# A change to a kernel

A Trainium2 kernel in raw Bass. Each change is traced through the code before it is run; then its result is given, and at the end why.

## The inputs

From the reference program:

~~~python
D_MODEL = 1024
BATCH = 1
SEQ = 256
DEPTH = 2
PLE_DIM = 256
MLA_HEADS = 8
MLA_NOPE = 64
MLA_ROPE = 32
MLA_V = 64
MLA_QK = MLA_NOPE + MLA_ROPE
MLA_Q_LORA = 384
MLA_KV_LORA = 128
ROPE_THETA = 10000.0
Q_BLOCK = 128
FNET_GROUPS = 4
GQA_Q_HEADS = 8
GQA_KV_HEADS = 2
GQA_GROUP = GQA_Q_HEADS // GQA_KV_HEADS
GQA_HEAD_DIM = 64
WINDOW = 128
WIN_BLOCK = 128
FFN_DIM = -(-8 * D_MODEL // (3 * 256)) * 256
RMS_EPS = 1e-6
IN_SPLITS = (MLA_Q_LORA, MLA_KV_LORA, MLA_ROPE,
             GQA_Q_HEADS * GQA_HEAD_DIM, GQA_KV_HEADS * GQA_HEAD_DIM, GQA_KV_HEADS * GQA_HEAD_DIM,
             D_MODEL, D_MODEL, D_MODEL)
IN_COLS = sum(IN_SPLITS)
N_HEADS = 16
HEAD_DIM = 64
ATTN_DIM = N_HEADS * HEAD_DIM
ROT_DIM = HEAD_DIM // 4
ROPE_THETA_2 = 500000.0
D_FF = 2816
FFN_RESIDUAL_WEIGHT = 0.5
N_A_LAYERS = DEPTH // 2
N_B_LAYERS = DEPTH - N_A_LAYERS
DILATION_PAIRS = ((128, 1), (512, 4), (2048, 16))
MOBA_BLOCK = 256
MOBA_TOPK = 3
MOBA_Q_CHUNK = 32
def setup_inputs(seed=0):
    out = dict(first_inputs(seed))
    for name, value in second_inputs(seed + 1).items():
        if name != "x":
            out[name + "_2"] = value
    return out
def setup_inputs(seed=0):
    import zlib
    import numpy as np
    out = dict(_drawn_inputs(seed))
    spreads = {}
    factors = {'mla_q_norm': 3.635,
     'gqa_sink': 5.743,
     'ffn1_norm_2': 8.0,
     'mix_norm_2': 8.0,
     'ffn2_norm_2': 8.0,
     'kv_norm_2': 8.0,
     'final_norm_2': 2.727}
    for name, (base, spread) in spreads.items():
        noise = np.random.default_rng([zlib.crc32(name.encode()), seed]).standard_normal(out[name].shape)
        drawn = base * np.exp(spread * noise) if base else spread * noise
        out[name] = __import__('jax').numpy.asarray(drawn.astype(out[name].dtype))
    for name, factor in factors.items():
        out[name] = (out[name] * factor).astype(out[name].dtype)
    return out
~~~

## The kernel

This version passes the check below. Parts that the changes do not touch are left out, as marked.

~~~python
import math
from collections import namedtuple
from contextlib import ExitStack
import numpy as np
import concourse.bass as bass
from concourse import mybir
P = 128
S = 256
T = S // P
D = 1024
DT = D // P
DEPTH = 2
# ... lines 13 to 19 left out
G_HD, G_KV = 64, 2
THETA1 = 10000.0
FGROUPS = 4
FW = D // FGROUPS
# ... lines 24 to 34 left out
SLOTS = 3
UW = 2048
NYQ = FW // 2
FCOLS = FW + 2
# ... lines 39 to 47 left out
U_Z, U_UQ, U_UKV, U_DFT = 0, 6, 8, 9
# ... lines 49 to 56 left out
HF_Z, HF_UQ, HF_UKV, HF_F, HF_GB, HF_BB, HF_GA, HF_BA, HF_GC, HF_BC, HF_OUT, HF_PROJ, HF_DOWN, HF_PG = (
# ... lines 58 to 74 left out
CLASSES = {
# ... lines 76 to 86 left out
PER_LAYER = dict(
    landed=32 * UNITS1 // SLOTS, hi=UNITS1, lo=UNITS1,
    half_done=len(HALF1), turn_done=len(TURN1), score_done=2 * H1, gu_done=2 * NCH, pair_done=H1,
    half_hi=3 * FGROUPS, mirror_hi=FGROUPS, mirror_lo=FGROUPS, turn_hi=TURN_HI1.count("1"), pair_hi=H1,
# ... lines 91 to 101 left out
def unit_ends():
# ... lines 103 to 108 left out
    def wide(units, hf):
# ... lines 110 to 119 left out
    one += [("half_done", HF_F + 3 * FGROUPS)]
    for c in range(4):
        one += [*plain(1), ("half_done", HF_GB + 2 * c + 2)]
    for units, hf in ((4, HF_GA), (2, HF_BA), (4, HF_GC), (2, HF_BC),
                      (4, HF_OUT), (1, HF_PROJ)):
        one += wide(units, hf)
    one += ffn(0, HF_DOWN) + wide(4, HF_PG)
    assert len(one) == UNITS1
    per_layer, used = used, 0
    def values(hf):
        return [*wide(2, hf), *wide(2, hf + 2)]
    two = ffn(0, 0) + wide(4, 2) + wide(4, 4) + values(6) + wide(4, 10)
    two += ffn(2 * NCH, 12) + wide(4, 14) + ffn(4 * NCH, 16)
    two += wide(4, 18) + values(20) + wide(4, 24) + ffn(6 * NCH, 26)
    return one, two, per_layer
ENDS1, ENDS2, PER_LAYER["used"] = unit_ends()
class Ready:
    def __init__(self, before=None, amid=None, rest=None, seam=False, rows_first=(), in_parts=None, part_there=None):
        self.before = before or (lambda t, kt: None)
        self.amid = amid or (lambda t, kt: None)
        self.rest = rest or (lambda t, kt: None)
# ... lines 141 to 146 left out
class Place:
# ... lines 148 to 150 left out
    def at(self, name, n):
        key = {"landed": "landed", "gain_in": "gain_in"}.get(name.rstrip("0123456789"), name)
        per = PER_LAYER[key]
        if self.layer is None:
            v = DEPTH * per + n
        elif n >= 0:
            v = self.layer * per + n
        else:
            assert DEPTH == 2
            v = self.layer * (per + n)
        if self.chunk is not None:
            v = v + self.chunk * PER_CHUNK[key]
        return v if key in BY_DMA else v + BASE
    def read(self, cls, k):
        one, two = CLASSES[cls]
        if self.layer is None and k >= 0:
            return two[k], f"{cls}_read_{two[k]}", two[: k + 1].count(two[k])
# ... lines 168 to 182 left out
def two_blocks(nc, A, out):
    ctx = ExitStack()
    with ctx:
# ... lines 186 to 195 left out
        both = sb("act", [P, DT, 2, S], F32R)
# ... lines 197 to 225 left out
        with block1:
# ... lines 227 to 230 left out
            four_hi = b1("four_hi", [P, DT, S], F32R)
            xg = under("xg", [P, T, D])
            four_lo = b1("four_lo", [P, DT, S], F32R)
# ... lines 234 to 240 left out
            fa_hi = b1("fa_hi", [P, T, 2 * FW], F32R)
            fa_lo = b1("fa_lo", [P, T, 2 * FW], F32R)
# ... lines 243 to 261 left out
            o2_lo = b2("o2_lo", [P, DT, S], F32R)
        ps = ctx.enter_context(nc.psum_tensor("ps", [P, 8, 512], F32))
        hq = h[:, 0:T * H1 * QK].rearrange("p (t h c) -> p t h c", t=T, h=H1)
        ht = h[:, :].rearrange("p (t n) -> p t n", t=T)
        junk = prob[:, :, :, :].rearrange("p a t n -> p (a t n)")
        flat_alibi = alibi[:, :, :, :].rearrange("p a t n -> p (a t n)")
        late_products = 4 * T * (H1 // 2) * (ROPE // 2)
        dist_at = alibi[:, :, :, :].rearrange("p a t n -> p (a t n)")
# ... lines 270 to 275 stand in the diff
                    flat[:, 2 * S:4 * S].rearrange("p (j n) -> p j n", j=CH // P))
        sems = {}
        def sem(name):
            if name not in sems:
                sems[name] = ctx.enter_context(nc.semaphore(name))
            return sems[name]
        counted = [sem(name) for name in PER_LAYER if name not in BY_DMA]
        landed = [sem(f"landed{s}") for s in range(SLOTS)]
# ... lines 284 to 286 left out
        s_parts = sem("parts")
# ... lines 288 to 301 left out
        def u_view(buf, u, kts, cols):
            return buf[:, u % SLOTS, 0:kts * cols].rearrange("p (k n) -> p k n", k=kts)
        def unit_words(u):
# ... lines 305 to 309 left out
            return {U_UKV: 1024, U_DFT: 2 * 3 * FCOLS}.get(u, UW)
        @blk.sync
        def _(sp):
            w = Place()
            def load(u, parts):
                sp.wait_ge(sem("lo"), w.at("lo", u - SLOTS + 1))
                assert len(parts) == 2
                for dst, src in parts:
# ... lines 318 to 321 left out
            def wide(u, name, li, k0, n0=0):
                v = u_view(raw, u, 2, D)
                load(u, [(v[:, k:k + 1, :], block(name, li, k0 + k, 1, n0, D)) for k in range(2)])
            def ffn_units(u, names, li):
                wg, wu, wd = names
                def gu(u, k0, n0):
                    v = raw[:, u % SLOTS, :].rearrange("p (k g n) -> p k g n", k=4, g=2)
                    parts = []
                    for g, name in enumerate((wg, wu)):
                        src = A[name][bass.ds(li, 1), k0 * P:(k0 + 4) * P, bass.ds(n0, CH)]
                        parts.append((v[:, :, g, :], src.rearrange("a (k p) n -> p (a k) n", p=P)))
                    load(u, parts)
                def down(u, row0):
                    v = u_view(raw, u, 2, D)
                    parts = []
                    for k in range(2):
                        src = A[wd][bass.ds(li, 1), bass.ds(row0 + k * P, P), :]
                        parts.append((v[:, k, :], src.rearrange("a p n -> p (a n)")))
                    load(u, parts)
# ... lines 341 to 357 left out
            with sp.Fori(0, DEPTH) as li:
# ... lines 359 to 371 left out
                v = u_view(raw, U_DFT, 2, 3 * FCOLS)
                load(U_DFT, [(v[:, k, :], A["dft"][k * P:(k + 1) * P, :]) for k in range(2)])
# ... lines 374 to 379 left out
                for u0, g0, br, name, tiles in ((U_GATE_A, 0, U_BR_A, "w_branch_a", 4),
                                                (U_GATE_C, 2, U_BR_C, "w_branch_c", 4)):
                    for j in range(4):
                        wide(u0 + j, "w_in", li, 2 * j, Z_SMALL + g0 * D)
                    for j in range(tiles // 2):
                        wide(br + j, name, li, 2 * j)
                for j in range(4):
                    wide(U_OUT + j, "w_out", li, 2 * j)
                wide(U_PROJ, "w_ple_proj", li, 0)
                ffn_units(U_FFN, ("w_ffn_gate", "w_ffn_up", "w_ffn_down"), li)
                for j in range(4):
                    wide(U_PGATE + j, "w_ple_gate", li, 2 * j)
# ... lines 392 to 397 left out
            for n in range(2):
                for j in range(4):
                    wide(u + j, "a_w_qkv_2", 0, 2 * j, n * D)
# ... lines 401 to 406 left out
            for j in range(4):
                wide(u + j, "a_w_o_2", 0, 2 * j)
# ... lines 409 to 419 left out
            for j in range(4):
                wide(u + j, "b_w_q_2", 0, 2 * j)
# ... lines 422 to 425 left out
            for j in range(4):
                wide(u + 8 + j, "b_w_o_2", 0, 2 * j)
# ... lines 428 to 436 left out
        def _(pe):
# ... lines 438 to 451 left out
            def product(parts, start, stop, weights_lo=None, amid=None, rows_lo=None, rows_first=False, half=None):
                def by_lo_weights(last_pass):
                    if weights_lo is not None:
                        weights_lo()
                    for i, (outs, hi, lo, whs, wls) in enumerate(parts):
                        if amid is not None:
                            amid(i)
                        for o, a in zip(outs, wls):
                            last = nc.tensor.matmul(o, hi, a, start=False,
                                                    stop=last_pass and stop and i == len(parts) - 1)
                    return last
                def by_lo_rows(last_pass):
                    if rows_lo is not None:
                        rows_lo()
                    for i, (outs, hi, lo, whs, wls) in enumerate(parts):
                        for o, a in zip(outs, whs):
                            last = nc.tensor.matmul(o, lo, a, start=False,
                                                    stop=last_pass and stop and i == len(parts) - 1)
                    return last
                for i, (outs, hi, lo, whs, wls) in enumerate(parts):
                    if half is not None and 2 * i == len(parts):
                        half()
                    for o, a in zip(outs, whs):
                        nc.tensor.matmul(o, hi, a, start=start and i == 0, stop=False)
                if rows_first:
                    by_lo_rows(False)
                    return by_lo_weights(True)
                by_lo_weights(False)
                return by_lo_rows(True)
# ... lines 481 to 509 left out
            def rows(k, name, n, src=None, ahead=AHEAD_TWO, first_turned=False, rows_first=(), in_parts=None,
# ... lines 511 to 535 left out
                def rest(t, kt):
                    if kt % 4 == 0:
                        was_read("turn", k + 2 * t + kt // 4)
# ... lines 539 to 559 left out
            def ffn(u, gu, tn, hf, ready, between=None, by_columns=False):
# ... lines 561 to 640 left out
                def down(u, c, tiles=range(T), between=None):
# ... lines 642 to 647 left out
                    for t in tiles:
# ... lines 649 to 654 left out
                        last = product([(outs, hi[:, k, t * P:(t + 1) * P], lo[:, k, t * P:(t + 1) * P],
                                         [vh[:, k, n * 512:(n + 1) * 512] for n in range(2)],
                                         [vl[:, k, n * 512:(n + 1) * 512] for n in range(2)]) for k in range(2)],
                                       start, stop, rows_lo=between)
# ... lines 659 to 688 left out
            def head(i, sc, tn, q, k, v, causal):
# ... lines 690 to 720 left out
                def output(kt):
                    c0 = kt * P if causal else 0
                    o = ps[VD * odd:VD * (odd + 1), 3 if causal else 5 + 2 * (pair % 2), c0:S]
                    return nc.tensor.matmul(o, v[:, kt], probT[:, sc % 2, kt, c0:S],
# ... lines 725 to 740 left out
                last.then_inc(sem("pair_done"), 1)
# ... lines 742 to 779 left out
            def layer1():
# ... lines 781 to 814 left out
                for j in range(2):
# ... lines 816 to 818 left out
                    for t in range(T):
# ... lines 820 to 822 left out
                        last = product([([ps[:, 4 + 2 * t, 0:cols]], co_hi[:, k, t * P:(t + 1) * P],
# ... lines 824 to 836 left out
                for t in range(T):
                    free_before("half", HF_UKV + t)
                    last = product([([ps[:, 4 + 2 * t + n, :] for n in range(2)],
# ... lines 840 to 843 left out
                dh, dl = u_view(whi, U_DFT, 2, 3 * FCOLS), u_view(wlo, U_DFT, 2, 3 * FCOLS)
                def over_width(g, between=None):
                    for t in range(T):
                        if t == 1 and between is not None:
                            between()
                        hf = HF_F + 3 * g + t
                        free_before("half", hf)
                        last = product([([ps[:, 4 + 2 * (hf % 2), 0:FCOLS]], act_hi[:, 2 * g + k, t * P:(t + 1) * P],
                                         act_lo[:, 2 * g + k, t * P:(t + 1) * P],
                                         [dh[:, k, 0:FCOLS]], [dl[:, k, 0:FCOLS]]) for k in range(2)], True, True)
                        last.then_inc(sem("half_done"), 1)
                def over_tokens(g):
                    hf = HF_F + 3 * g + 2
                    free_before("half", hf)
                    pe.wait_ge(sem("half_hi"), w.at("half_hi", 3 * g + T))
                    def width_lo_there():
# ... lines 860 to 875 stand in the diff
                pe.wait_ge(sem("q_ready"), w.at("q_ready", 2))
                for e in range(4):
                    g, t = e // 2, e % 2
                    turn(TN_Q + e, lambda j: hq[:, t, 4 * g + j, :], 4, QK, e)
                pe.wait_ge(sem("k_ready"), w.at("k_ready", 1))
                was_read("half", HF_UKV + 1)
                pe.wait_ge(sem("kv_late"), w.at("kv_late", 1))
# ... lines 883 to 889 left out
                for i in range(H1):
                    heads.append(head(i, i, TN_HEAD + i, halves2(qT[0:QK, i, :]), kT[0:QK, i, :],
                                      v1[:, :, i, :], False))
                for i in range(H1):
                    n, odd = i // (H1 // G_KV), i % 2
                    part = slice(G_HD * odd, G_HD * (odd + 1))
                    heads.append(head(i, H1 + i, TN_HEAD + H1 + i, halves2(qcT[part, i // 2, :]),
                                      kcT[part, 0 if n == odd else 1, :],
                                      vc[:, :, n * G_HD:(n + 1) * G_HD], False))
                def half_job(i, hi, lo, tiles=range(T)):
# ... lines 900 to 902 left out
                    for t in tiles:
# ... lines 904 to 906 left out
                        last = product([([ps[:, 4 + 2 * t, :]], hi[:, 4 * j + k, t * P:(t + 1) * P],
# ... lines 908 to 917 left out
                for g in range(1, FGROUPS):
                    others += [lambda g=g: over_width(g), lambda g=g: over_tokens(g)]
                others += [lambda i=i: half_job(i, act_hi, act_lo) for i in range(4)]
                branch = [lambda i=i: half_job(i, four_hi, four_lo) for i in range(4, 7)]
                branch += [lambda t=t: half_job(7, four_hi, four_lo, (t,)) for t in range(T)]
                def first_branch():
                    was_read("half", HF_F + 3 * FGROUPS - 1)
# ... lines 925 to 948 left out
                for t in range(T):
                    if t == 1:
                        was_read("half", HF_OUT)
                    last = product([([ps[:, 4 * t + n, :] for n in range(2)],
# ... lines 953 to 1010 left out
            def beside(steps, ready=None):
# ... lines 1012 to 1016 left out
                return Ready(first.before, amid, first.rest, first.seam)
            def heads_here(sc):
                nonlocal tn
                heads = []
                for i in range(H2):
                    part = slice(HD2 * (i % 2), HD2 * (i % 2 + 1))
                    heads.append(head(i, sc + i, tn + i, halves2(qT2[part, i // 2, :]), kT2[part, i // 2, :],
# ... lines 1024 to 1026 left out
            def value_block(c, j, t, hi, lo, steps=None):
# ... lines 1028 to 1036 left out
                last = product([([ps[:, 4 + 2 * t, :]], hi[:, 4 * j + k, t * P:(t + 1) * P],
# ... lines 1038 to 1127 left out
        def scale_of(w, n):
            c = stat_of(w, n)
            return stat[:, c, 1:2]
# ... lines 1131 to 1133 left out
        def _(act):
            w = Place()
            done = [0]
            def split(n, halves=False, ended=False):
                for _ in range(n):
# ... lines 1139 to 1148 left out
                    if in_two:
                        nc.scalar.activation(whi[:, u % SLOTS, 0:half], raw[:, u % SLOTS, 0:half], ACT.Copy)\
                            .then_inc(s_split_half if ended else sem("first_hi"), 1)
                    nc.scalar.activation(whi[:, u % SLOTS, half:words], raw[:, u % SLOTS, half:words], ACT.Copy)\
                        .then_inc(sem("hi"), 1)
                    done[0] += 1
            def turned_hi(k, dst, n=4, bank=None):
                act.wait_ge(sem("turn_done"), w.at("turn_done", k + 1))
                bank = 2 + k % 2 if bank is None else bank
                nc.scalar.activation(dst, ps[:, bank, 0:n * P].rearrange("p (j c) -> p j c", j=n),
                                     ACT.Copy).then_inc(sem("turn_hi"), 1)
            def turned_copy(k, dst, n=4, rows=P, bank=None):
                act.wait_ge(sem("turn_done"), w.at("turn_done", k + 1))
                bank = 2 + k % 2 if bank is None else bank
                nc.scalar.activation(dst, ps[0:rows, bank, 0:n * P].rearrange("p (j c) -> p j c", j=n),
                                     ACT.Copy).then_inc(sem("turn_read_a"), 1)
# ... lines 1165 to 1170 left out
            def half_bank(hf, banks=1):
                return ps[:, 4 + 2 * (hf % 2):4 + 2 * (hf % 2) + banks, :].rearrange("p b n -> p (b n)")
            def square(n, src, scale=None):
                words = src.shape[-1]
                act.wait_ge(sem("squared"), w.at("squared", n))
                nc.scalar.activation(junk[:, 0:words], src, ACT.Square, scale=scale or float(words) ** -0.5,
# ... lines 1177 to 1180 left out
            def ffn(gu, tn, norm, between=None):
                nth = gu // (2 * NCH)
                scale_row, _, up_sum = scale_places(w)
                def silu(gu, t):
                    act.wait_ge(sem("gu_done"), w.at("gu_done", gu + t + 1))
                    nc.scalar.activation(hid[:, t, :], ps[:, t, 0:CH], ACT.Silu, scale=scale_of(w, norm + t))\
# ... lines 1187 to 1190 left out
                def columns_hi(n):
                    act.wait_ge(sem("times"), w.at("times", nth * 2 * COLUMNS + n))
                    nc.scalar.activation(hid_hi[:, :, :], hid[:, :, :], ACT.Copy).then_inc(sem("inner_hi"), 1)
                def inner_there(c):
                    act.wait_ge(sem("inner_lo"), w.at("inner_lo", nth * COLUMNS + c))
                def low_half(n, dst, g):
                    act.wait_ge(sem("gu_done"), w.at("gu_done", gu + n))
                    nc.scalar.activation(dst[:, :, :], ps[:, 2 * g:2 * g + 2, S:2 * S], ACT.Copy)\
# ... lines 1199 to 1234 left out
            def exps(i, scale=None, sink_h=None, causal=False):
# ... lines 1236 to 1243 left out
                for t in range(T):
                    cols = (t + 1) * P if causal else S
                    src = prob[:, i % PROBS, t, 0:cols] if scale is None else ps[:, i % 2, t * S:t * S + cols]
                    last = nc.scalar.activation(prob[:, i % PROBS, t, 0:cols], src, ACT.Exp, bias=nm[:, t:t + 1],
                                                scale=scale or (-1.0 if causal else 1.0),
                                                accum_out=sm[:, t:t + 1])
                last.then_inc(sem("expd" if scale is None else "score_read_a"), 1)
            def probs_turned(sc, tn, causal):
                act.wait_ge(sem("turn_done"), w.at("turn_done", tn + 1))
                bank = ps[:, 2 if causal else 2 + tn % 2, :].rearrange("p (k n) -> p k n", k=T)
                if causal:
                    nc.scalar.activation(probT[:, sc % 2, 0, :], bank[:, 0, :], ACT.Copy)
                    nc.scalar.activation(probT[:, sc % 2, 1, P:S], bank[:, 1, P:S], ACT.Copy)\
                        .then_inc(sem("turn_read_a"), 1)
                else:
                    nc.scalar.activation(probT[:, sc % 2, :, :], bank, ACT.Copy).then_inc(sem("turn_read_a"), 1)
            def pair_hi(pair, dst):
                act.wait_ge(sem("pair_done"), w.at("pair_done", pair + 1))
                src = ps[:, 3 if w.layer is None else 5 + 2 * (pair % 2), 0:S]
                nc.scalar.activation(dst, src, ACT.Copy).then_inc(sem("pair_hi"), 1)
# ... lines 1264 to 1266 left out
            def layer1():
                square_second()
                for t in range(T):
                    act.wait_ge(sem("half_read_v"), w.at("half_read_v", HF_Z + t + 1))
# ... lines 1271 to 1280 left out
                for j in range(2):
                    for t in range(T):
# ... lines 1283 to 1285 left out
                        nc.scalar.activation(h[:, t * 2 * cols + j * cols:t * 2 * cols + (j + 1) * cols],
                                             half_bank(HF_UQ + 2 * j + t)[:, 0:cols], ACT.Copy)\
# ... lines 1288 to 1290 left out
                def split_part(c):
# ... lines 1292 to 1296 left out
                    part = slice(c * unit_words(u) // 2, (c + 1) * unit_words(u) // 2)
                    ins = nc.scalar.activation(whi[:, u % SLOTS, part], raw[:, u % SLOTS, part], ACT.Copy)
# ... lines 1299 to 1301 left out
                early = slice(0, H1 // 2)
                for t in range(T):
                    half_there(HF_UKV + t)
                    kv = half_bank(HF_UKV + t, 2).rearrange("p (h c) -> p h c", h=H1)
                    nc.scalar.activation(kfull[:, t, early, 0:NOPE], kv[:, early, 0:NOPE], ACT.Copy)
                    nc.scalar.activation(v1[:, t, early, :], kv[:, early, NOPE:NOPE + VD], ACT.Copy)\
                        .then_inc(sem("half_read_a"), 1)
                def width_hi(g):
# ... lines 1310 to 1328 stand in the diff
                    if k == TN_K:
                        split_part(1)
                    for g in range(2):
                        turned_copy(k + 2 * g, dst[0:QK, 4 * g:4 * g + 4, 0:P], 4, QK, 2 * g)
                heads = 2 * H1
                def head_exps(i):
                    if i < H1:
                        exps(i, scale=float(QK) ** -0.5)
                    elif i < heads:
                        exps(i, sink_h=i - H1)
                def other(x):
                    if x < 2 * FGROUPS - 1:
# ... lines 1341 to 1345 left out
                    x -= 2 * FGROUPS - 1
                    if x in (1, 3):
                        for t in range(T):
                            half_there(HF_GB + x - 1 + t)
                            n0 = x // 2 * (D // 2)
                            nc.scalar.activation(gate[:, t, n0:n0 + D // 2], half_bank(HF_GB + x - 1 + t),
                                                 ACT.Sigmoid, scale=scale_of(w, t)).then_inc(sem("half_read_a"), 1)
# ... lines 1353 to 1375 left out
                for gate_hf, before in ((HF_GA, ("half_read_v", 6 + 12 + 4)), (HF_GC, ("merged", 2))):
                    split(2)
                    for t in range(T):
                        half_there(gate_hf + t)
                        act.wait_ge(sem(before[0]), w.at(before[0], before[1] - 1 + t))
                        nc.scalar.activation(gate[:, t, :], half_bank(gate_hf + t, 2), ACT.Sigmoid, scale=scale_of(w, t))\
# ... lines 1382 to 1392 left out
                def copy_proj(t):
                    half_there(HF_PROJ + t)
                    src = ps[:, 4 * t:4 * t + 2, :].rearrange("p b n -> p (b n)")
                    nc.scalar.activation(gate[:, t, :], src, ACT.Copy).then_inc(sem("half_read_a"), 1)
                def square_half(n, hf, scale=None):
                    half_there(hf)
                    square(n, half_bank(hf, 2), scale)
# ... lines 1400 to 1421 left out
                def gate_e(t):
                    half_there(HF_PG + t)
                    nc.scalar.activation(eb[:, t, :], half_bank(HF_PG + t, 2), ACT.Sigmoid)\
# ... lines 1425 to 1448 left out
            def first_hi(t):
                for g, (there, n) in enumerate(((s_turned, t + 1), (sem("h_ready"), w.at("h_ready", t + 1)))):
                    act.wait_ge(there, n)
                    nc.scalar.activation(act_hi[:, 4 * g:4 * g + 4, t * P:(t + 1) * P],
                                         ht[:, t, g * 512:(g + 1) * 512].rearrange("p (j c) -> p j c", j=4),
                                         ACT.Copy).then_inc(sem("turn_hi"), 1)
# ... lines 1455 to 1471 left out
            def square_tile(ready, t):
                act.wait_ge(sem("half_read_v"), w.at("half_read_v", ready + t + 1))
# ... lines 1474 to 1508 left out
            def copy_values(c, t, norm):
                half_there(hf + 2 * c + t)
                nc.scalar.activation(v2[:, t, c * 512:(c + 1) * 512], half_bank(hf + 2 * c + t), ACT.Identity,
                                     scale=scale_of(w, norm + t)).then_inc(sem("half_read_a"), 1)
# ... lines 1513 to 1588 left out
        def _(dve):
# ... lines 1590 to 1607 left out
            def rest(dst, src, hi):
                return nc.vector.tensor_tensor(dst, src, hi.bitcast(F32), ALU.subtract)
# ... lines 1610 to 1628 left out
            def half_bank(hf, banks=1):
                return ps[:, 4 + 2 * (hf % 2):4 + 2 * (hf % 2) + banks, :].rearrange("p b n -> p (b n)")
            def scaled(n, g, dst, src, cols=None):
                dve.wait_ge(sem("inverse"), w.at("inverse", n + 1))
                dve.wait_ge(sem(f"gain_in{g % 2}"), w.at(f"gain_in{g % 2}", 16 * ((g + 1) // 2)))
                row = gains[:, g % 2, :] if cols is None else gains[:, g % 2, cols[0]:cols[1]]
# ... lines 1635 to 1641 left out
            def ffn(gu, tn, norm, share, first=None, then=None):
# ... lines 1643 to 1668 left out
                def columns_lo():
                    dve.wait_ge(sem("inner_hi"), w.at("inner_hi", nth * COLUMNS + 1))
                    rest(hid_lo[:, :, :], hid[:, :, :], hid_hi[:, :, :]).then_inc(sem("inner_lo"), 1)
# ... lines 1672 to 1686 left out
                for t in range(T):
                    nc.vector.tensor_scalar(fold[:, t:t + 1], scale_of(w, norm + t), share, None, ALU.mult)
# ... lines 1689 to 1710 left out
            def shifts(i, add=None, scale=1.0, sink_h=None, causal=False):
                mx, nm, _, _, _ = soft_of(i)
                dve.wait_ge(sem("score_done"), w.at("score_done", i + 1))
                if add is None:
                    link(nc.vector.tensor_reduce(mx, ps[:, i % 2, :].rearrange("p (t n) -> p t n", t=T),
                                                 AX.X, ALU.max))
                    nc.vector.tensor_scalar(nm, mx, -scale, None, ALU.mult).then_inc(sem("shift"), 1)
# ... lines 1718 to 1721 left out
                if sink_h is None:
                    for t in range(T):
                        cols = (t + 1) * P if causal else S
                        last = nc.vector.tensor_tensor_reduce(
                            out=prob[:, i % PROBS, t, 0:cols], in0=ps[:, i % 2, t * S:t * S + cols],
                            in1=add[:, t, 0:cols], scale=-scale, scalar=3e38, op0=ALU.add, op1=ALU.min,
# ... lines 1728 to 1730 left out
                for t in range(T):
                    cols = (t + 1) * P if causal else S
                    last = nc.vector.tensor_tensor_reduce(
                        out=prob[:, i % PROBS, t, 0:cols], in0=ps[:, i % 2, t * S:t * S + cols],
                        in1=add[:, t, 0:cols], scale=scale, scalar=-3e38, op0=ALU.add, op1=ALU.max,
# ... lines 1736 to 1752 left out
            def pair_lo(pair, dst, hi):
                dve.wait_ge(sem("pair_hi"), w.at("pair_hi", pair + 1))
                src = ps[:, 3 if w.layer is None else 5 + 2 * (pair % 2), 0:S]
                rest(dst, src, hi).then_inc(sem("pair_read_v"), 1)
            def residual(n, g, hf, t):
                scaled(n, g, ht[:, t, :], half_bank(hf, 2)).then_inc(sem("half_read_v"), 1)
# ... lines 1759 to 1762 left out
            def gained_half(n, g, hf, t, norm):
                dve.wait_ge(sem("squared"), w.at("squared", n + 1))
                dve.wait_ge(sem(f"gain_in{g % 2}"), w.at(f"gain_in{g % 2}", 16 * ((g + 1) // 2)))
                nc.vector.scalar_tensor_tensor(ht[:, t, :], half_bank(hf, 2), scale_of(w, norm), gains[:, g % 2, :],
                                               ALU.mult, ALU.mult).then_inc(sem("half_read_v"), 1)
# ... lines 1768 to 1776 left out
            def layer1():
                nonlocal half_hi
                half_hi = 0
                def z_half(c, t):
# ... lines 1781 to 1785 left out
                    nc.vector.tensor_scalar(zs[:, t, n0:n0 + cols], half_bank(hf, 2)[:, c % 2 * 512:c % 2 * 512 + cols],
                                            scale_of(w, t), None, ALU.mult)\
                        .then_inc(sem("half_read_v"), 1)
# ... lines 1789 to 1820 left out
                for t in range(T):
                    at = (slice(None), slice(None), slice(t * P, (t + 1) * P))
# ... lines 1823 to 1827 left out
                def query_products(t):
                    r, nh = ROPE // 2, H1 // 2
                    half_there(HF_UQ + 2 + t)
                    q = half_bank(HF_UQ + 2 + t)[:, 0:nh * QK].rearrange("p (h c) -> p h c", h=nh)
# ... lines 1832 to 1838 left out
                def split_part(c):
# ... lines 1840 to 1842 left out
                    part = (slice(None), u % SLOTS, slice(c * half, (c + 1) * half))
                    ins = rest(wlo[part], raw[part], whi[part])
# ... lines 1845 to 1849 left out
                                                   ALU.mult, ALU.max).then_inc(sem("mask_abs"), 1)
                dve.wait_ge(s_parts, DISTANCE_STEPS)
                for t in range(T):
                    query_products(t)
                    split_part(t)
                def width_lo(g):
                    nonlocal half_hi
# ... lines 1857 to 1864 stand in the diff
                    nonlocal half_hi
# ... lines 1866 to 1877 stand in the diff
                    kv = half_bank(HF_UKV + t, 2).rearrange("p (h c) -> p h c", h=H1)
                    nc.vector.tensor_copy(kfull[:, t, late_heads, 0:NOPE], kv[:, late_heads, 0:NOPE])
                    last = nc.vector.tensor_copy(v1[:, t, late_heads, :], kv[:, late_heads, NOPE:NOPE + VD])
                last.then_inc(sem("kv_late"), 1)
                absolute_distances()
                width_lo(0)
                for k, dst in ((TN_Q, qT), (TN_K, kT)):
# ... lines 1885 to 1889 left out
                def grouped_shifts(i):
                    dve.wait_ge(sem("alibi"), w.at("alibi", i - H1 + 1))
                    shifts(i, add=alibi[:, i % 2], scale=float(G_HD) ** -0.5, sink_h=i - H1)
                def head_shifts(i):
                    if i < H1:
                        shifts(i, scale=float(QK) ** -0.5)
# ... lines 1896 to 1913 left out
                def other(x):
                    if x < 2 * FGROUPS - 1:
# ... lines 1916 to 1920 left out
                    x -= 2 * FGROUPS - 1
                    for c, t in {5: ((0, 0), (0, 1)), 7: ((1, 0),), 8: ((1, 1),)}.get(x, ()):
# ... lines 1923 to 1925 left out
                        times_gate(ht, t, n0, n0 + D // 2, HF_GB + 2 * c + t, half_bank(hf))
# ... lines 1927 to 1929 left out
                def times_gate(dst, t, n0, n1, gate_hf, src):
                    _, name, k = w.read("half", gate_hf)
                    dve.wait_ge(sem(name), w.at(name, k))
                    nc.vector.tensor_tensor(dst[:, t, n0:n1], gate[:, t, n0:n1], src, ALU.mult)\
                        .then_inc(sem("half_read_v"), 1)
# ... lines 1935 to 1948 left out
                def add_branch(t, gate_hf, hf, ready):
                    half_there(hf)
                    times_gate(gate, t, 0, D, gate_hf, half_bank(hf, 2))
# ... lines 1952 to 1960 left out
                for t in range(T):
                    at = (slice(None), slice(None), slice(t * P, (t + 1) * P))
# ... lines 1963 to 1967 left out
                kept = [(slice(None), (U_OUT + 1) % SLOTS, slice(c * UW // 2, (c + 1) * UW // 2)) for c in range(2)]
                rest(wlo[kept[0]], raw[kept[0]], whi[kept[0]]).then_inc(sem("out_lo"), 1)
                add_branch(1, HF_GC + 1, HF_BC + 1, "h_ready")
                rest(wlo[kept[1]], raw[kept[1]], whi[kept[1]]).then_inc(sem("lo"), 1)
# ... lines 1972 to 2033 left out
                kept = [(slice(None), u % SLOTS, slice(c * UW // 2, (c + 1) * UW // 2)) for c in range(2)]
                rest(wlo[kept[0]], raw[kept[0]], whi[kept[0]]).then_inc(sem("seam_lo"), 1)
# ... lines 2036 to 2039 left out
                rest(wlo[kept[1]], raw[kept[1]], whi[kept[1]]).then_inc(sem("lo"), 1)
# ... lines 2041 to 2047 left out
                rest(wlo[kept[0]], raw[kept[0]], whi[kept[0]]).then_inc(sem("second_lo"), 1)
                add_embedded(13, 1)
                rest(wlo[kept[1]], raw[kept[1]], whi[kept[1]]).then_inc(sem("lo"), 1)
# ... lines 2051 to 2053 left out
            half_hi = 0
# ... lines 2055 to 2082 left out
            def parts(ins):
# ... lines 2084 to 2111 left out
            def add_tile(t, scale):
                half_there(hf + t)
                if scale is None:
                    nc.vector.tensor_tensor(xs[:, t, :], xs[:, t, :], half_bank(hf + t, 2), ALU.add)\
                        .then_inc(sem("half_read_v"), 1)
                else:
                    nc.vector.scalar_tensor_tensor(xs[:, t, :], half_bank(hf + t, 2), fold[:, t:t + 1], xs[:, t, :],
                                                   ALU.mult, ALU.add).then_inc(sem("half_read_v"), 1)
# ... lines 2120 to 2136 left out
            def split_half(c):
# ... lines 2138 to 2143 left out
                ins = nc.vector.tensor_tensor(wlo[:, u % SLOTS, cols], raw[:, u % SLOTS, cols],
# ... lines 2145 to 2246 left out
        def _(pool):
# ... lines 2248 to 2286 left out
            def distances():
                n_parts = [PART_STEPS]
                def parts(ins):
# ... lines 2290 to 2292 left out
                for t in range(T):
                    parts(nc.gpsimd.tensor_scalar(mask[:, t, :], kf[:, 0, :], posf[:, 1, t:t + 1], 4096.0,
                                                  ALU.subtract, ALU.mult))
                    parts(nc.gpsimd.tensor_scalar(df[:, t, :], kf[:, 1, :], posf[:, 2, t:t + 1], None, ALU.subtract))
                pool.wait_ge(s_parts, n_parts[0])
                for t in range(T):
                    parts(nc.gpsimd.tensor_tensor(mask[:, t, :], df[:, t, :], mask[:, t, :], ALU.add))
# ... lines 2300 to 2306 left out
            def layer1(li):
# ... lines 2308 to 2312 left out
                pool.wait_ge(sem("pair_done"), w.at("pair_done", 0))
# ... lines 2314 to 2316 left out
                pool.wait_ge(sem("half_read_v"), w.at("half_read_v", HF_Z + 6))
# ... lines 2318 to 2327 left out
                for j in range(2):
                    pool.wait_ge(sem("half_read_a"), w.at("half_read_a", 2 * j + 2))
                    some = slice(j * nh, (j + 1) * nh)
# ... lines 2331 to 2342 left out
                pool.wait_ge(sem("pair_done"), w.at("pair_done", H1))
# ... lines 2344 to 2354 left out
                late = slice(3 * D // 4, D)
# ... lines 2356 to 2392 left out
            part2 = float(np.float32(math.floor((two_pi - part1) * 2.0 ** 21) / 2.0 ** 21))
            part3 = float(np.float32(two_pi - part1 - part2))
            magic = 1.5 * 2.0 ** 23
            for which in range(2):
# ... lines 2397 to 2401 left out
                for part in (part1, part2, part3):
                    table(nc.gpsimd.tensor_scalar(whole, turns_, -part, None, ALU.mult))
# ... lines 2404 to 2426 left out
            def rotate_heads(buf, ready, after, n_ready):
                v = buf[:, :, :].rearrange("p t (h c) -> p t h c", h=H2)
                for t in range(T):
                    one = slice(t, t + 1)
# ... lines 2431 to 2456 left out
            pool.wait_ge(s_end_squared, 1)
            link(nc.gpsimd.tensor_tensor(stat[:, here, 1:2], stat[:, here, 0:1], stat[:, right, 0:1], ALU.add))
            nc.gpsimd.tensor_tensor(stat[:, here, 1:2], stat[:, here, 1:2], half_pow[:, :], ALU.pow)\
                .then_inc(sem("inverse"), 1)
def host_constants():
    i = np.arange(S)
    angle = 2 * np.pi * (np.outer(i, i) % S) / S
# ... lines 2464 to 2470 stand in the diff
    freq1 = freq1.astype(np.float32).reshape(1, half)
    half = ROT // 2
    freq2 = (np.float32(THETA2) ** (-np.arange(half, dtype=np.float32) / np.float32(half))).astype(np.float32)
    ang2 = (np.arange(S, dtype=np.float32)[:, None] * freq2[None, :]).astype(np.float64)
    trig2 = np.stack([np.cos(ang2), np.sin(ang2)]).astype(np.float32)
    back = i[:, None] - i[None, :]
    count = np.zeros((S, S))
    for window, step in WINDOWS:
        count += (back >= 0) & (back <= window) & (back % step == 0)
    first = np.where(count > 0, np.log(np.maximum(count, 1)) * HD2 ** 0.5, -BIG)
    second = np.where(back >= 0, 0.0, -BIG)
    masks = np.stack([first, second]).astype(np.float32)
    return dict(dft=dft, freq1=freq1, trig2=trig2, masks=masks)
# ... lines 2484 to 2487 left out
def device_arrays(inputs):
    arrays = {n: np.ascontiguousarray(inputs[n]) for n in ("x", "p", "positions", "gqa_sink", *_WEIGHTS)}
    rows = []
    for i in range(DEPTH):
        latent = np.zeros(D, np.float32)
# ... lines 2493 to 2496 left out
    for i in range(DEPTH):
        rows += [inputs["ffn1_norm_2"][i], inputs["mix_norm_2"][i], inputs["ffn2_norm_2"][i]]
        if i == 0:
            rows.append(inputs["kv_norm_2"])
    rows.append(inputs["final_norm_2"])
    arrays["gains"] = np.stack([np.asarray(r, np.float32) for r in rows])
    arrays["first_col"] = np.ascontiguousarray(arrays["gains"][0].reshape(DT, P).T)
    up = np.arange(NYQ)
    order = np.concatenate([up, [NYQ], FW - up[1:]])
    order = np.concatenate([g * FW + order for g in range(FGROUPS)])
    arrays["w_branch_b"] = np.ascontiguousarray(arrays["w_branch_b"][:, order, :])
    arrays.update(host_constants())
    return arrays
def kernel(**inputs):
# ... lines 2511 to 2513 left out
    arrays = device_arrays({k: np.asarray(v) for k, v in inputs.items()})
# ... lines 2515 to 2520 left out
~~~

## The check

Each version is built for the chip and then run in the instruction-level simulator with its race detector on. The run must end, and the outputs must be finite and agree with the reference within bounds. A version can fail by a data race, a semaphore race, a deadlock, NaN or inf, wrong values, a read of memory that it has not written, or a refusal by the build. The simulator fills memory that was never written with NaN and refuses most reads of bytes that still belong to an earlier tile.

## Change 1, to the kernel above

~~~diff
--- before.py
+++ after.py
@@ -270,6 +270,11 @@
         ki = dist_at[:, 0:2 * S].bitcast(I32).rearrange("p (a n) -> p a n", a=2)
         kf = probT[:, :, :, :].rearrange("p a t n -> p (a t n)")[:, 0:2 * S].rearrange("p (a n) -> p a n", a=2)
         df = dist_at[:, 2 * S:4 * S].rearrange("p (t n) -> p t n", t=T)
+        def fa_place(g):
+            return 32 * (FGROUPS - 1 - g)
+        def width_parts(buf, t, g):
+            two = buf[:, t, :].rearrange("p (a n) -> p a n", a=2)
+            return two[:, :, fa_place(g):fa_place(g) + P + 1]
         def scale_places(w):
             flat = q2[:, 0, :] if w.layer is None else dist_at
             return (flat[:, 0:S], flat[:, S:2 * S].rearrange("p (t n) -> p t n", t=T),
@@ -860,16 +865,19 @@
                         for t in range(T):
                             was_read("half", HF_F + 3 * g + t)
                     bank = ps[:, 4 + 2 * (hf % 2), :]
+                    wide = FCOLS if g < FGROUPS - 1 else S
                     parts = []
                     for t in range(T):
                         for part, c0 in ((0, FCOLS), (1, 2 * FCOLS)):
-                            a = part * P
-                            parts.append(([bank[:, 0:FCOLS]], fa_hi[:, t, a:a + P], fa_lo[:, t, a:a + P],
-                                          [dh[:, t, c0:c0 + FCOLS]], [dl[:, t, c0:c0 + FCOLS]]))
-                    product(parts, True, True, rows_lo=width_lo_there)
-                    last = product([([bank[0:1, S:2 * S]], fa_hi[:, t, FW:FW + 1], fa_lo[:, t, FW:FW + 1],
-                                     [dh[:, t, FCOLS:FCOLS + S]], [dl[:, t, FCOLS:FCOLS + S]]) for t in range(T)],
-                                   True, True)
+                            a = fa_place(g) + part * FW
+                            parts.append(([bank[:, 0:wide]], fa_hi[:, t, a:a + P], fa_lo[:, t, a:a + P],
+                                          [dh[:, t, c0:c0 + wide]], [dl[:, t, c0:c0 + wide]]))
+                    last = product(parts, True, True, rows_lo=width_lo_there)
+                    if g == FGROUPS - 1:
+                        rows_ = slice(fa_place(g) + FW + P, fa_place(0) + FW + P + 1)
+                        last = product([([bank[0:fa_place(0) + 1, S:2 * S]], fa_hi[:, t, rows_], fa_lo[:, t, rows_],
+                                         [dh[:, t, FCOLS:FCOLS + S]], [dl[:, t, FCOLS:FCOLS + S]]) for t in range(T)],
+                                       True, True)
                     last.then_inc(sem("half_done"), 1)
                 unit_there(U_DFT)
                 over_width(0)
@@ -1310,19 +1318,27 @@
                     for t in range(T):
                         hf = HF_F + 3 * g + t
                         half_there(hf)
-                        nc.scalar.activation(fa_hi[:, t, 0:FCOLS], half_bank(hf)[:, 0:FCOLS], ACT.Identity,
-                                             scale=scale_of(w, t))\
+                        src = half_bank(hf)[:, 0:FCOLS].rearrange("p (a n) -> p a n", a=2)
+                        nc.scalar.activation(width_parts(fa_hi, t, g), src, ACT.Identity, scale=scale_of(w, t))\
                             .then_inc(sem("half_hi"), 1)
                 def tokens_hi(g):
                     hf = HF_F + 3 * g + 2
                     half_there(hf)
                     bank = half_bank(hf)
-                    nc.scalar.activation(four_hi[:, 2 * g + 1, :], bank[:, S:0:-1], ACT.Copy)\
-                        .then_inc(sem("mirror_hi"), 1)
-                    nc.scalar.activation(four_hi[:, 2 * g, :], bank[:, 0:S], ACT.Copy)
-                    act.wait_ge(sem("mirror_hi"), w.at("mirror_hi", g + 1))
-                    nc.scalar.activation(four_hi[0:1, 2 * g + 1, :], bank[0:1, S:2 * S], ACT.Copy)\
-                        .then_inc(sem("half_hi"), 1)
+                    if g == FGROUPS - 1:
+                        nc.scalar.activation(four_hi[:, 2 * g + 1, 0:1], bank[:, 0:1], ACT.Copy)
+                        nc.scalar.activation(four_hi[:, 2 * g + 1, 1:S], bank[:, S - 1:0:-1], ACT.Copy)\
+                            .then_inc(sem("mirror_hi"), 1)
+                    else:
+                        nc.scalar.activation(four_hi[:, 2 * g + 1, :], bank[:, S:0:-1], ACT.Copy)\
+                            .then_inc(sem("mirror_hi"), 1)
+                    last = nc.scalar.activation(four_hi[:, 2 * g, :], bank[:, 0:S], ACT.Copy)
+                    if g == FGROUPS - 1:
+                        act.wait_ge(sem("mirror_hi"), w.at("mirror_hi", FGROUPS))
+                        for q in range(FGROUPS):
+                            row = fa_place(q)
+                            last = nc.scalar.activation(four_hi[0:1, 2 * q + 1, :], bank[row:row + 1, S:2 * S], ACT.Copy)
+                    last.then_inc(sem("half_hi"), 1)
                 split_part(0)
                 width_hi(0)
                 for k, dst in ((TN_Q, qT), (TN_K, kT)):
@@ -1857,8 +1873,9 @@
                     for t in range(T):
                         half_hi += 1
                         dve.wait_ge(sem("half_hi"), w.at("half_hi", half_hi))
-                        nc.vector.scalar_tensor_tensor(fa_lo[:, t, 0:FCOLS], half_bank(HF_F + 3 * g + t)[:, 0:FCOLS],
-                                                       scale_of(w, t), fa_hi[:, t, 0:FCOLS].bitcast(F32),
+                        src = half_bank(HF_F + 3 * g + t)[:, 0:FCOLS].rearrange("p (a n) -> p a n", a=2)
+                        nc.vector.scalar_tensor_tensor(width_parts(fa_lo, t, g), src, scale_of(w, t),
+                                                       width_parts(fa_hi, t, g).bitcast(F32),
                                                        ALU.mult, ALU.subtract)\
                             .then_inc(sem("half_read_v"), 1)
                 def tokens_lo(g):
@@ -1866,12 +1883,20 @@
                     half_hi += 1
                     dve.wait_ge(sem("half_hi"), w.at("half_hi", half_hi))
                     bank = half_bank(HF_F + 3 * g + 2)
-                    rest(four_lo[:, 2 * g + 1, :], bank[:, S:0:-1], four_hi[:, 2 * g + 1, :])\
-                        .then_inc(sem("mirror_lo"), 1)
-                    rest(four_lo[:, 2 * g, :], bank[:, 0:S], four_hi[:, 2 * g, :])
-                    dve.wait_ge(sem("mirror_lo"), w.at("mirror_lo", g + 1))
-                    rest(four_lo[0:1, 2 * g + 1, :], bank[0:1, S:2 * S], four_hi[0:1, 2 * g + 1, :])\
-                        .then_inc(sem("half_read_v"), 1)
+                    if g == FGROUPS - 1:
+                        rest(four_lo[:, 2 * g + 1, 0:1], bank[:, 0:1], four_hi[:, 2 * g + 1, 0:1])
+                        rest(four_lo[:, 2 * g + 1, 1:S], bank[:, S - 1:0:-1], four_hi[:, 2 * g + 1, 1:S])\
+                            .then_inc(sem("mirror_lo"), 1)
+                    else:
+                        rest(four_lo[:, 2 * g + 1, :], bank[:, S:0:-1], four_hi[:, 2 * g + 1, :])\
+                            .then_inc(sem("mirror_lo"), 1)
+                    last = rest(four_lo[:, 2 * g, :], bank[:, 0:S], four_hi[:, 2 * g, :])
+                    if g == FGROUPS - 1:
+                        dve.wait_ge(sem("mirror_lo"), w.at("mirror_lo", FGROUPS))
+                        for q in range(FGROUPS):
+                            row = fa_place(q)
+                            last = rest(four_lo[0:1, 2 * q + 1, :], bank[row:row + 1, S:2 * S], four_hi[0:1, 2 * q + 1, :])
+                    last.then_inc(sem("half_read_v"), 1)
                 late_heads = slice(H1 // 2, H1)
                 for t in range(T):
                     half_there(HF_UKV + t)
@@ -2464,7 +2489,7 @@
     c, s = np.cos(angle) / 16.0, np.sin(angle) / 16.0
     none = np.zeros((S, 1))
     wide = np.arange(FCOLS) % S
-    dft = np.concatenate([c[:, 0:NYQ], none, -s[:, 1:NYQ], c[:, NYQ:NYQ + 1], none,
+    dft = np.concatenate([c[:, 0:NYQ], none, none, -s[:, 1:NYQ], c[:, NYQ:NYQ + 1],
                           c[:, wide], s[:, wide]], axis=1).astype(np.float32)
     half = ROPE // 2
     freq1 = (np.float32(THETA1) ** (-np.arange(half, dtype=np.float32) / np.float32(half)))
~~~

### Trace

1. Hunks in order.
   - Setup: `fa_place(g)` and `width_parts` over `fa_hi`/`fa_lo` ([P, T, 512]).
   - PE `over_tokens`: stationary offsets, `wide`, and one Nyquist product at g=3. Bank is 4 or 6; semaphores `half_done`, `half_hi`, `half_read_v`.
   - ACT `width_hi`/`tokens_hi`: destinations in `fa_hi` and `four_hi`, with `mirror_hi` and `half_hi`.
   - DVE `width_lo`/`tokens_lo`: the same on `fa_lo` and `four_lo`, with `mirror_lo` and `half_read_v`.
   - Host: column order of `dft`.

2. Shapes of the first hunk. FW=256, NYQ=128, FCOLS=258. `fa_place` gives 96, 64, 32, 0 for g=0..3. `two` is [P, 2, 256], and the slice is 129 wide. For g=0 it covers 96..224 of each half, inside 256. The source `[:, 0:FCOLS]` split with a=2 is [P, 2, 129], so shapes match on ACT and on all three tensor operands on DVE.

3. Does the host order fit the halves? The new width columns are c[0:128] at 0..127, zeros at 128 and 129, -s[1:128] at 130..256, and c[128] at 257. The total is 258. Half 0 is cosines then a zero; half 1 is a zero, 127 sines, then Nyquist at index 128. `c0` = 258 and 516 still point at the two later 258-column tables, because the length did not change. The PE stationary slices start at `fa_place(g) + part * FW` and take 128, giving the cosines and then (zero, sines). These are the rows that the old offsets 0 and 128 selected.

4. Do the Nyquist columns survive to g=3? Upper-half writes are g=0: 352..480, g=1: 320..448, g=2: 288..416, g=3: 256..384. Nyquist sits at 480, 448, 416 and 384. Each later group stops below all earlier Nyquist columns, so none is overwritten. `rows_` is slice(384, 481), 97 columns. Columns 385..415 hold g=2 data, 417..447 g=1 data, 449..479 g=0 data, so every column read has been written. The result is 97 output partitions; rows 0, 32, 64, 96 are groups 3, 2, 1, 0, which equals `row = fa_place(q)`. The declaration of `fa_hi` and `fa_lo` is 512 wide per tile. Whether something in the left-out lines uses their upper columns between groups is not shown.

5. PSUM at g=3. The main product writes `bank[:, 0:256]` and ends with stop. The second product has start true and outputs `bank[0:97, 256:512]`. The Trainium skill's PSUM page says that such a start clears the bits, not the data, of the 2 KiB bank on the quadrants written. Here that is all four, and the first group is already finished, so its data stays. Later matmuls of the second product find their bits set by its first matmul (t=0) and accumulate; the flag is `start and i == 0`, only once. No two accumulation groups are open together. For g<3, columns 0..257 are written with `wide`=258 and nothing else touches the bank.

6. Mirror values. For g<3, `bank[:, S:0:-1]` takes 256..1, and column 256 repeats column 0 through `wide = np.arange(FCOLS) % S`. For g=3, column 256 holds Nyquist or is unwritten on rows 97..127. Could it be read as a mirror? No: `four_hi[..., 0:1]` comes from `bank[:, 0:1]`, and 1:S comes from `bank[:, S - 1:0:-1]`, which is 255 elements, 255..1. The DVE side has the same two pieces. Row 0 of the odd slots for g<3 first receives a finite mirror value and is replaced at g=3.

7. Order of `fa` reads. The second product reads `fa_hi` and `fa_lo` of all groups. `pe.wait_ge(sem("half_hi"), ... 3 * g + T)` at g=3 waits for 11, covering all width writes by ACT. `width_lo_there` waits on DVE's width reads at g=3 inside the main product, before its low rows and so before the second product; earlier groups come earlier in the same DVE count. Overwrite side: `width_hi(g+1)` follows `half_there(hf)`, whose `half_done` comes from `over_width(g+1)`. PE issues that after `over_tokens(g)`, and matmuls complete in program order. The earlier token product has therefore ended its reads, and it waited for DVE's `width_lo(g)`, which reads `fa_hi`. In the next layer the same chain protects the old columns.

8. Counts. `mirror_hi` gets one increment in either branch, 4 per layer as in `mirror_hi=FGROUPS`; the wait at g=3 is for 4 and follows the fourth increment in ACT's queue, so it can be met. `half_hi` gets 2+1 per group, 12 total, matching `3 * FGROUPS`. `mirror_lo` is the same with 4. `half_done` has one increment per `over_tokens`, on the main product's last matmul for g<3 and on the Nyquist product's last for g=3. That keeps the `HF_F + 3 * FGROUPS` unit end after the final read of the DFT unit.

9. Can ACT's row write at g=3 meet an earlier access of `four_hi` row 0? The earlier writes are the mirrors for q=0..3. The q=3 single-column write has no increment, but it precedes the 1:S write that increments `mirror_hi`, and the ScalarE queue is strict FIFO. Strict FIFO is about queueing; the kernel elsewhere also hangs one increment on the later of two ACT writes (`kfull` then `v1`). A remaining doubt is whether the race detector counts the earlier as finished. Since the later instruction on one in-order pipe signals at its completion, the wait covers the earlier one. DVE's earlier reads of `four_hi` for q<3 are in `tokens_lo(q)`, before `width_lo(3)`. `over_tokens(3)` waits for the latter before its `half_done`, which ACT waits on. That closes the write-after-read. The same reasoning on DVE with `mirror_lo` covers `four_lo`.

10. Do the branch products read `four_hi` or `four_lo` early? For q<3 the row is now final only at g=3. `first_branch` waits `was_read("half", HF_F + 3 * FGROUPS - 1)`, which is the increment that `tokens_lo(3)` hangs on its last `rest`. Its call site is left out. The list order puts four act jobs before the branch jobs, after `over_tokens(3)`. The visible job outputs are banks `4 + 2 * t`, which include the bank of hf = HF_F+11, so refilling that bank needs DVE's read of it. The body's own wait line is left out, but bank reuse requires it.

11. Operand legality. `bank[row:row + 1, S:2 * S]` starts at partitions 0, 32, 64, 96, the starts of quadrants, with partition 0 as destination. The DVE `rest` has one PSUM input and one SBUF input (`four_hi[0:1]`). The skill's limit of one PSUM tensor input is kept, and the different-quadrant hang concerns two SBUF inputs, which do not occur. The 97-partition matmul output starts at 0 and is 256 columns inside one bank. All PSUM reads are 4-byte. DVE's bank reads follow `half_hi`, now on ACT's last row copy, so there is no collision; PE refills only after DVE's last row read.

12. Weighing. Layout, mirror, Nyquist rows, counts and ordering all close. The riskiest new access is the 97-column stationary read of `fa_hi`/`fa_lo` over columns kept since g=0. It closes on the descending `32 * (FGROUPS - 1 - g)` and on `width_lo_there`. What remains open is left-out users of the upper `fa` columns and the detector's view of the uncounted single-column write. The forecast is a pass.

Verdict before the run: it passes the check (chance of passing: 86 in 100).

### Result

The version passed the check. It also gave the right result on a Trainium2 chip.

## Why change 1 passed

A near version failed with a data race:

~~~text
PsumBankConflict: PSUM bank conflict (core 0): Activation READ(ps) and the earlier PE WRITE(ps) both use PSUM bank 5, partitions 96-127, and nothing orders them: the earlier instruction is PE instruction #440 and engine Activation is only synchronized with PE instructions through #434.
Prior Instruction I-1638 :  PE Matmult out=[dt.float32@ps_set+264704:[[4096, 64], [1, 256]]] in=[dt.float32@probT_set+768:[[1024, 128], [1, 256]], dt.float32@v1_set+832:[[1024, 128], [1, 64]]] start_tensor_calc=False stop_tensor_calc=True tile_size=(128, 64) tile_position=(0, 64)  update:S[pair_done]++1
[cut]
~~~

From that version to this one (the hunks that bear on the fault; 2 others are left out):

~~~diff
--- before.py
+++ after.py
@@ -271,5 +271,4 @@
         kf = probT[:, :, :, :].rearrange("p a t n -> p (a t n)")[:, 0:2 * S].rearrange("p (a n) -> p a n", a=2)
         df = dist_at[:, 2 * S:4 * S].rearrange("p (t n) -> p t n", t=T)
-        middle_bank = ps[:, 5, S:2 * S]
         def fa_place(g):
             return 32 * (FGROUPS - 1 - g)
@@ -867,14 +866,15 @@
                             was_read("half", HF_F + 3 * g + t)
                     bank = ps[:, 4 + 2 * (hf % 2), :]
+                    wide = FCOLS if g < FGROUPS - 1 else S
                     parts = []
                     for t in range(T):
                         for part, c0 in ((0, FCOLS), (1, 2 * FCOLS)):
                             a = fa_place(g) + part * FW
-                            parts.append(([bank[:, 0:FCOLS]], fa_hi[:, t, a:a + P], fa_lo[:, t, a:a + P],
-                                          [dh[:, t, c0:c0 + FCOLS]], [dl[:, t, c0:c0 + FCOLS]]))
+                            parts.append(([bank[:, 0:wide]], fa_hi[:, t, a:a + P], fa_lo[:, t, a:a + P],
+                                          [dh[:, t, c0:c0 + wide]], [dl[:, t, c0:c0 + wide]]))
                     last = product(parts, True, True, rows_lo=width_lo_there)
                     if g == FGROUPS - 1:
                         rows_ = slice(fa_place(g) + FW + P, fa_place(0) + FW + P + 1)
-                        last = product([([middle_bank[0:fa_place(0) + 1, :]], fa_hi[:, t, rows_], fa_lo[:, t, rows_],
+                        last = product([([bank[0:fa_place(0) + 1, S:2 * S]], fa_hi[:, t, rows_], fa_lo[:, t, rows_],
                                          [dh[:, t, FCOLS:FCOLS + S]], [dl[:, t, FCOLS:FCOLS + S]]) for t in range(T)],
                                        True, True)
@@ -1326,6 +1326,11 @@
                     half_there(hf)
                     bank = half_bank(hf)
-                    nc.scalar.activation(four_hi[:, 2 * g + 1, :], bank[:, S:0:-1], ACT.Copy)\
-                        .then_inc(sem("mirror_hi"), 1)
+                    if g == FGROUPS - 1:
+                        nc.scalar.activation(four_hi[:, 2 * g + 1, 0:1], bank[:, 0:1], ACT.Copy)
+                        nc.scalar.activation(four_hi[:, 2 * g + 1, 1:S], bank[:, S - 1:0:-1], ACT.Copy)\
+                            .then_inc(sem("mirror_hi"), 1)
+                    else:
+                        nc.scalar.activation(four_hi[:, 2 * g + 1, :], bank[:, S:0:-1], ACT.Copy)\
+                            .then_inc(sem("mirror_hi"), 1)
                     last = nc.scalar.activation(four_hi[:, 2 * g, :], bank[:, 0:S], ACT.Copy)
                     if g == FGROUPS - 1:
@@ -1333,5 +1338,5 @@
                         for q in range(FGROUPS):
                             row = fa_place(q)
-                            last = nc.scalar.activation(four_hi[0:1, 2 * q + 1, :], middle_bank[row:row + 1, :], ACT.Copy)
+                            last = nc.scalar.activation(four_hi[0:1, 2 * q + 1, :], bank[row:row + 1, S:2 * S], ACT.Copy)
                     last.then_inc(sem("half_hi"), 1)
                 split_part(0)
~~~

The place most likely to break is where the shared Nyquist rows go in PSUM. The line that keeps it right is `bank[0:fa_place(0) + 1, S:2 * S]`, with `bank` being `4 + 2 * (hf % 2)`, so bank 4 or 6. The `half_done`, `half_hi` and `half_read_v` chain already orders that bank. Room for it comes from `wide = FCOLS if g < FGROUPS - 1 else S`; column 256 no longer repeats column 0 in the last group, so the mirror takes `bank[:, 0:1]` and `bank[:, S - 1:0:-1]`.

The near version used `middle_bank = ps[:, 5, S:2 * S]`. Bank 5 is also a head-output bank, `5 + 2 * (pair % 2)`. The message's PE write starts at 264704 = 64 * 4096 + 5 * 512: partitions 64-127, bank 5, columns 0-255, with an update of `pair_done`. The Activation read on partitions 96-127 is likely `middle_bank[row:row + 1, :]` at row 96. Activation was synchronized only through #434, not #440.

The columns are disjoint, which does not help: the Trainium skill's PSUM page makes bank × quadrant the unit, and the message reports the same unit. Whether the near version harms a chip was not run.

The trace in hindsight. The forecast was right. Steps 5 and 11 decided it, by keeping the Nyquist product in the bank that `half_hi` and DVE's last row read already guard. The trace never set that bank against the head outputs in banks 5 and 7, the real alternative hazard, and ranked the kept `fa` columns as riskiest instead.

Step 6 is false in "column 256 holds Nyquist": at g=3 only rows 0, 32, 64 and 96 do; the other written rows up to 96 hold products of leftover `fa` columns. Its conclusion stands, since column 256 is not read as a mirror.

The pass settles the doubts on other users of the upper `fa` columns and on the uncounted single-column write. Steps 4, 7 and 10 rested partly on left-out lines; step 9 rested on an inference about in-order completion.

To carry over. When a result moves to spare columns of a PSUM bank, list every engine's accesses to that bank and quadrant, disjoint columns included, and check that an existing semaphore chain orders them. If the columns are freed by narrowing another product, check each reader of the dropped columns.
